# A change to a kernel

A Trainium2 kernel in Tile for eight cores. Each change is traced through the code before it is run; then its result is given, and at the end why.

## The inputs

From the reference program:

~~~python
D_MODEL = 1024
BATCH = 1
SEQ = 512
DEPTH = 1
GRID_W = 64
CTX_LEN = 256
N_HEADS = 4
D_KEY = D_MODEL // 2
D_VAL = D_MODEL
HEAD_K = D_KEY // N_HEADS
HEAD_V = D_VAL // N_HEADS
DECAY_RANK = 16
DECAY_TAU = 16.0
CHUNK = 64
D_CONV = D_MODEL
CONV_W = 3
D_FF = ((-(-8 * D_MODEL // 3)) + 255) // 256 * 256
EPS = 1e-6
IN_SPLITS = (D_KEY, D_KEY, D_VAL, D_VAL, 2 * DECAY_RANK, D_CONV, D_CONV, D_CONV, D_MODEL, D_MODEL)
N_IN = sum(IN_SPLITS)
kernel_name = "hybrid_gla_shortconv_dit_block"
_drawn_inputs = setup_float32
def setup_float32(seed: int = 0) -> dict:
    key = jax.random.key(0)
    ks = jax.random.split(key, 20)
    nrm = lambda k, shape, s: jax.random.normal(k, shape, jnp.float32) * s
    return {
        "x": nrm(ks[0], (BATCH, SEQ, D_MODEL), 1.0),
        "c": nrm(ks[1], (BATCH, D_MODEL), 1.0),
        "ctx": nrm(ks[2], (BATCH, CTX_LEN, D_MODEL), 1.0),
        "c_ctx": nrm(ks[3], (D_MODEL,), 1.0),
        "w_ada": nrm(ks[4], (DEPTH, D_MODEL, 6 * D_MODEL), 0.5 * D_MODEL ** -0.5),
        "b_ada": nrm(ks[5], (DEPTH, 6 * D_MODEL), 0.01),
        "g_mix": 1.0 + nrm(ks[6], (DEPTH, D_MODEL), 0.02),
        "w_in": nrm(ks[7], (DEPTH, D_MODEL, N_IN), D_MODEL ** -0.5),
        "w_dec_up": nrm(ks[8], (DEPTH, 2, DECAY_RANK, D_KEY), DECAY_RANK ** -0.5),
        "b_dec": nrm(ks[9], (DEPTH, 2, D_KEY), 0.1),
        "g_head": 1.0 + nrm(ks[10], (DEPTH, HEAD_V), 0.02),
        "w_gla_out": nrm(ks[11], (DEPTH, D_VAL, D_MODEL), D_VAL ** -0.5),
        "w_conv": nrm(ks[12], (DEPTH, CONV_W, D_CONV), CONV_W ** -0.5),
        "w_conv_out": nrm(ks[13], (DEPTH, D_CONV, D_MODEL), D_CONV ** -0.5),
        "w_mix_out": nrm(ks[14], (DEPTH, D_MODEL, D_MODEL), D_MODEL ** -0.5),
        "g_ffn": 1.0 + nrm(ks[15], (DEPTH, D_MODEL), 0.02),
        "w_ffn_in": nrm(ks[16], (DEPTH, D_MODEL, 2 * D_FF), D_MODEL ** -0.5),
        "w_ffn_out": nrm(ks[17], (DEPTH, D_FF, D_MODEL), D_FF ** -0.5),
        "g_final": 1.0 + nrm(ks[18], (D_MODEL,), 0.02),
    }
def setup_float32(seed=0):
    import zlib
    import numpy as np
    out = dict(_drawn_inputs(seed))
    spreads = {}
    factors = {'ctx': 14.554,
     'c_ctx': 22.611,
     'b_ada': 4.45,
     'g_mix': 6.622,
     'w_dec_up': 3.214,
     'b_dec': 64.0,
     'g_head': 176.717,
     'g_ffn': 64.0,
     'g_final': 23.818}
    for name, (base, spread) in spreads.items():
        noise = np.random.default_rng([zlib.crc32(name.encode()), seed]).standard_normal(out[name].shape)
        drawn = base * np.exp(spread * noise) if base else spread * noise
        out[name] = __import__('jax').numpy.asarray(drawn.astype(out[name].dtype))
    for name, factor in factors.items():
        out[name] = (out[name] * factor).astype(out[name].dtype)
    return out
def setup_inputs():
    return {k: jnp.asarray(v).astype(jnp.bfloat16) for k, v in setup_float32(0).items()}
~~~

## The kernel

This version passes the check below. Lines that stand in the diff are not repeated here, as marked.

~~~python
from contextlib import ExitStack
from concourse import mybir
import concourse.bass as bass
ACT = mybir.ActivationFunctionType
ALU = mybir.AluOpType
ENG = mybir.EngineType
BF = mybir.dt.bfloat16
F32 = mybir.dt.float32
U16 = mybir.dt.uint16
EPS = 1e-6
CORES = ("core_a", "core_b", "hbm")
HEAD = ("core_a", "core_b")
def input_shard_spec():
    return {
        "w_dec_up": (None, None, None, HEAD),
        "b_dec": (None, None, HEAD),
        "g_head": (None, "hbm"),
        "w_conv": (None, None, CORES),
        "w_gla_out": (None, None, CORES),
        "w_conv_out": (None, None, CORES),
        "w_mix_out": (None, None, CORES),
        "w_ffn_out": (None, CORES, None),
        "g_final": (("core_b", "hbm"),),
    }
def kernel(tc, ins, outs):
    nc = tc.nc
    out = outs[0]
    V, A, P, TE, SP = nc.vector, nc.scalar, nc.gpsimd, nc.tensor, nc.sync
    pid = SP.partition_id()
    pid_v = V.partition_id()
    with ExitStack() as es:
        sb = es.enter_context(tc.sbuf_pool(name="sb", bufs=1))
        ps = es.enter_context(tc.psum_pool(name="ps", bufs=1))
        TAGS = {"ot": "xs", "w1s": "xn", "pt": "hT", "on0": "wada1", "on1": "xc",
                "fa00": "ek0", "fa01": "eq0", "fa02": "ek1", "fa10": "eq1", "fa11": "wc", "fa12": "ekk1",
                "ccs": "ek0", "t1": "eq0", "u": "ek1", "uc": "eq1", "tga": "ekk1", "tgb": "ekk2", "gs": "sp",
                "chs": "wc", "u0": "wc", "rB0": "Sall0", "rB1": "Sall1"}
        def T(name, shape, dt=BF):
            return sb.tile(shape, dt, name=name, tag=TAGS.get(name, name))
        def PSUM(tag, n):
            def mk(name, shape=(128, 512), dt=F32):
                return ps.tile(list(shape), dt, name=name, tag=tag, bufs=n)
            return mk
        PA, PB, PC = PSUM("A", 4), PSUM("B", 2), PSUM("C", 2)
        mod1g = T("mod1g", [128, 8, 4], F32)
        mod2g = T("mod2g", [128, 8, 4], F32)
        convg = T("convg", [128, 8, 512])
        ogg = [T(f"ogg{i}", [128, 8, 256]) for i in range(2)]
        ssg = [T(f"ssg{i}", [128, 8, 2], F32) for i in range(2)]
        mgg = [T(f"mgg{i}", [128, 8, 256]) for i in range(2)]
        x1g = [T(f"x1g{i}", [128, 8, 256]) for i in range(2)]
        s1g = [T(f"s1g{i}", [128, 8, 2], F32) for i in range(2)]
        fssg = [T(f"fssg{i}", [128, 8, 1], F32) for i in range(2)]
        pg, fing = ogg, mgg
        shared = [mod1g, mod2g, convg, *ogg, *ssg, *mgg, *x1g, *s1g, *fssg]
        cc = es.enter_context(
            tc.collective(replica_groups=[list(range(8))], shared_outs=[t[:] for t in shared], sems=len(shared) + 4)
        )
        sems = iter(cc.sems)
        es.enter_context(tc.manual_schedule(engines={ENG.PE, ENG.Activation, ENG.DVE, ENG.Pool, ENG.SP}))
        def gather(dst, src, pat="R p f -> S p R f", kind="repeat"):
            sem = next(sems)
            inc = cc.remote_dma_broadcast_einops(dst[:], src, remote_sem=sem, **{kind: pat})
            cc.wait_inc(sem, inc, acquire=[dst[:]])
        def ld(t, ap, eng=SP):
            eng.dma_start(out=t, in_=ap)
        nhalf = T("nhalf", [128, 8], F32)
        P.memset(nhalf[:], -0.5)
        def rpow(o, i, eps, n):
            t = T("rp_" + str(len(rp_n)), [128, 8], F32)
            rp_n.append(0)
            P.tensor_scalar(t[:, 0:n], i, eps, None, ALU.add)
            P.tensor_tensor(o, t[:, 0:n], nhalf[:, 0:n], ALU.pow)
        rp_n = []
        par1 = T("par1", [16, 128])
        par2 = T("par2", [128, 128])
        wada1 = T("wada1", [128, 8, 256])
        xs = T("xs", [128, 4, 1024])
# ... lines 79 to 89 stand in the diff
        ld(par2[0:8, :], ins["g_mix"][0, :].rearrange("(k p) -> k p", p=128), A)
        ld(par2[8:56, :], ins["b_ada"][0, :].rearrange("(k p) -> k p", p=128), A)
        ident = T("ident", [128, 128])
        ones = T("ones", [128, 128])
        masks = T("masks", [128, 2, 64])
        inc = [T(f"inc{d}", [128, 2, 64]) for d in range(2)]
        Md = [T(f"Md{d}", [128, 2, 64]) for d in range(2)]
        Mu = [T(f"Mu{d}", [128, 128]) for d in range(2)]
        V.memset(ident[:], 0.0)
        V.memset(wup32[:], 0.0)
        V.memset(ones[:], 1.0)
        V.memset(masks[:], 1.0)
        for d in range(2):
            V.memset(inc[d][:], 0.0)
            for hf in range(2):
                V.memset(inc[d][64 * hf:64 * hf + 64, hf, :], 1.0)
            V.memset(Mu[d][:], 1.0)
        P.affine_select(out=ident[:], in_=ident[:], pattern=[[-1, 128]], compare_op=ALU.not_equal,
                        fill=1.0, base=0, channel_multiplier=1)
        for d in range(2):
            pt_, cm_ = (1, -1) if d == 0 else (-1, 1)
            for hf in range(2):
                sl = slice(64 * hf, 64 * hf + 64)
                P.affine_select(out=inc[d][sl, hf, :], in_=inc[d][sl, hf, :], pattern=[[pt_, 64]],
                                compare_op=ALU.is_ge, fill=0.0, base=0, channel_multiplier=cm_)
                P.affine_select(out=masks[sl, d, :], in_=masks[sl, d, :], pattern=[[pt_, 64]],
                                compare_op=ALU.is_ge, fill=0.0, base=0, channel_multiplier=cm_)
            P.affine_select(out=Mu[d][:], in_=Mu[d][:], pattern=[[-pt_, 128]], compare_op=ALU.is_gt, fill=0.0,
                            base=0, channel_multiplier=-cm_)
        rep = T("rep", [32, 4, 32])
        V.tensor_copy(rep[:], ident[0:32, 0:32].unsqueeze(1).to_broadcast([32, 4, 32]))
        for d in range(2):
            V.tensor_copy(Md[d][:], inc[d][:])
            for hf in range(2):
                sub = slice(64 * hf + 32 * d, 64 * hf + 32 * d + 32)
                V.tensor_scalar(Md[d][sub, hf, :], Md[d][sub, hf, :], -1.0, None, ALU.add)
                V.memset(Md[d][sub, hf, 31 + d:32 + d], 1.0)
        for d in range(2):
            ld(wup32[16 * d:16 * d + 16, 128 * d:128 * d + 128], ins["w_dec_up"][0, d, :, :])
        ld(par2[56:64, :], ins["g_ffn"][0, :].rearrange("(k p) -> k p", p=128))
        ld(par2[64:65, :], ins["g_head"][:, :])
        ld(par2[65:68, :], ins["w_conv"][0, :, :])
        ld(bd[:], ins["b_dec"][:, :, :].rearrange("o d k -> o (d k)"))
        cp = PC("cp", [128, 16], BF)
        TE.transpose(cp[:], par1[:], ident[0:16, 0:16])
        cth = T("cth", [128, 16], F32)
        cs = T("cs", [128, 2, 8])
# ... lines 137 to 143 stand in the diff
                TE.matmul(m1p[:, t, :], lhsT=wada1[:, k, t * 128:(t + 1) * 128], rhs=cs[:, :, k], start=(k == 0), stop=(k == 7))
# ... lines 145 to 150 stand in the diff
        ld(w_dd[:], w_in[0, :, 3072:3104].rearrange("(k p) n -> p k n", p=128))
        def win(t, start, n=128):
            ld(t, w_in[0, :, bass.ds(start, n)].rearrange("(k p) n -> p k n", p=128))
            return t
        hd = (pid // 2) * 128
        w_kv = T("w_kv", [128, 8, 256])
        win(w_kv[:, :, 0:128], hd + 512)
        w_q = T("w_q", [128, 8, 128])
        win(w_q[:], hd)
        win(w_kv[:, :, 128:256], pid * 128 + 1024)
        ws = {}
        for name, c0 in (("g", 2048), ("cc", 4128), ("ch", 5152), ("cb", 3104), ("ga", 6176), ("gb", 7200)):
            ws[name] = T("w_" + name, [128, 8, 128])
            win(ws[name][:], pid * 128 + c0)
            if name == "cb":
                wada2 = T("wada2", [128, 8, 512])
                ld(wada2[:], ins["w_ada"][0, :, bass.ds(pid * 512 + 2048, 512)].rearrange("(k p) n -> p k n", p=128))
        xown = T("xown", [128, 4, 128])
        ld(xown[:], ins["x"][0, :, bass.ds(pid * 128, 128)].rearrange("(t p) n -> p t n", p=128))
        wo = {}
        for name in ("w_conv_out", "w_gla_out", "w_mix_out"):
            wo[name] = T("s_" + name, [128, 8, 128])
            ld(wo[name][:], ins[name][0, :, :].rearrange("(k p) n -> p k n", p=128))
        w1 = T("w1", [128, 8, 2, 352])
        for half in range(2):
            ld(w1[:, :, half, :], ins["w_ffn_in"][0, :, bass.ds(pid * 352 + 2816 * half, 352)].rearrange("(k p) n -> p k n", p=128))
        w2 = T("w2", [128, 3, 1024])
        ld(w2[:, 0:2, :], ins["w_ffn_out"][0, 0:256, :].rearrange("(k p) n -> p k n", p=128))
# ... lines 179 to 233 stand in the diff
        V.tensor_tensor(Am[:], m1v[:, 8:16, :], b1p[:].unsqueeze(2).to_broadcast([128, 8, 2]), ALU.add)
        V.tensor_tensor(Am[:], Am[:], col("gmix", 0, 8).unsqueeze(2).to_broadcast([128, 8, 2]), ALU.mult)
        V.tensor_tensor(Bm[:], m1v[:, 0:8, :], col("bada", 0, 8).unsqueeze(2).to_broadcast([128, 8, 2]), ALU.add)
        hT = T("hT", [128, 8, 512])
# ... lines 238 to 244 stand in the diff
        def proj(pt, w, rhs, ks=range(8)):
            for k in ks:
# ... lines 247 to 253 stand in the diff
        bdr = bd[:].unsqueeze(1).to_broadcast([1, 2, 256])
        def zp_mm(j, mk):
            zp = mk(f"zp{j}", [128, 2, 256])
            TE.matmul(zp[:], lhsT=ones[0:1, :], rhs=bdr, start=True, stop=False)
            for t in range(2):
                tok = (2 * j + t) * 128
                TE.matmul(zp[:, t, :], lhsT=dds[:, tok:tok + 128], rhs=wup[:], start=False, stop=(t == 1))
            A.activation(sp[:, 2 * j:2 * j + 2, :, :].rearrange("p t d k -> p (t d k)"), zp[:].rearrange("p t n -> p (t n)"),
                         ACT.Softplus, scale=-1.0)
        I16 = 1.0 / 16.0
# ... lines 264 to 297 stand in the diff
        ctp = PC("ctp", [128, 2, 2, 128])
        for d in range(2):
            for t in range(2):
                more = t == d
                TE.matmul(ctp[:, d, t, :], lhsT=sp[:, t, d, :], rhs=Mu[d][:], start=True, stop=not more)
                if more:
                    TE.matmul(ctp[:, d, t, :], lhsT=sp[:, 1 - t, d, :], rhs=ones[:], start=False, stop=True)
        ek = [T(f"ek{d}", [128, 512], F32) for d in range(2)]
        eq = [T(f"eq{d}", [128, 512], F32) for d in range(2)]
        emid = [T(f"emid{d}", [128, 8], F32) for d in range(2)]
        edec = [T(f"edec{d}", [128, 8], F32) for d in range(2)]
        ke = [T(f"ke{d}", [128, 8, 64]) for d in range(2)]
        kk = [T(f"kk{d}", [128, 8, 64]) for d in range(2)]
        qe = [T(f"qe{d}", [128, 8, 64]) for d in range(2)]
        qi = [T(f"qi{d}", [128, 8, 64]) for d in range(2)]
        wc = T("wc", [128, 2, 256], F32)
        kkc = T("kkc", [128, 2, 256])
        vs = T("vs", [128, 6, 128])
        sT = T("sT", [128, 2, 4, 128])
        P.memset(sT[:], 0.0)
        kkT = T("kkT", [128, 2, 6, 128])
        def flat(t):
            return t[:].rearrange("p n c -> p (n c)")
        def v_proj(p, h, n):
# ... lines 322 to 331 stand in the diff
        vcp = kvc[:, 256:512].rearrange("p (t n) -> p t n", t=2)
        v_proj(vcp, hc, 2)
        lo, hi = slice(0, 32), slice(32, 64)
        scp = []
        for d in range(2):
            eqv = eq[d][:].rearrange("p (n c) -> p n c", c=64)
            ekv = ek[d][:].rearrange("p (n c) -> p n c", c=64)
            mc, oc = (31, 63) if d == 0 else (32, 0)
            A.activation(eq[d][:], flat(dfp[d]), ACT.Exp, scale=-I16)
            A.activation(ek[d][:], flat(dfp[d]), ACT.Exp, scale=I16)
            V.tensor_copy(emid[d][:], eqv[:, :, mc])
            V.tensor_tensor(edec[d][:], eqv[:, :, mc], eqv[:, :, oc], ALU.mult)
            V.memset(eqv[:, :, mc:mc + 1], 1.0)
# ... lines 345 to 354 stand in the diff
            P.tensor_tensor(qi[d][:], qe[d][:], emid[d][:].unsqueeze(2).to_broadcast([128, 8, 64]), ALU.mult)
        for d in range(2):
            sc = PC(f"scp{d}", [128, 4, 2, 64])
            qa, qb = (hi, lo) if d == 0 else (lo, hi)
            o0 = 32 * d
            for pr in range(4):
                TE.matmul(sc[:, pr, :, qa], lhsT=ke[d][:, 2 * pr:2 * pr + 2, :].rearrange("p a b -> p (a b)"), rhs=qe[d][:, 2 * pr:2 * pr + 2, qa],
                          start=True, stop=True)
                for hf in range(2):
                    n, b = 2 * pr + hf, 64 * hf
# ... lines 365 to 371 stand in the diff
                TE.transpose(kt[:, 2 + t, :], kk[d][:, 2 * t:2 * t + 2, :].rearrange("p n c -> p (n c)"), ident[:])
            if d == 0:
                A.copy(kkT[:, d, :, :], kt[:])
# ... lines 375 to 386 stand in the diff
        for d in range(2):
# ... lines 388 to 401 stand in the diff
        proj(chp, ws["ch"], hT)
        def state(step):
            for d in range(2):
                n = step if d == 0 else 7 - step
                V.scalar_tensor_tensor(Sall[d][:, step + 1, :], Sall[d][:, step, :], edec[d][:, n:n + 1], kvt[(d, step)], ALU.mult, ALU.add)
        def select(d):
            qa, qb = (hi, lo) if d == 0 else (lo, hi)
            o0 = 32 * d
            for hf in range(2):
                b = 64 * hf
                for rows, q in ((slice(b, b + 64), qa), (slice(b + o0, b + o0 + 32), qb)):
                    nr = rows.stop - rows.start
                    V.copy_predicated(sT[rows, d, :, b + q.start:b + q.stop], masks[rows, d, q].unsqueeze(1).to_broadcast([nr, 4, 32]).bitcast(U16),
                                      scp[d][rows, :, hf, q])
        select(0)
        select(1)
        for step in range(4):
            state(step)
        for d in range(2):
            A.copy(Sb[d][:, 0:4, :], Sall[d][:, 0:4, :])
        for step in range(4, 7):
            state(step)
        A.activation(sg[:], gp[:], ACT.Silu)
        for d in range(2):
            A.copy(Sb[d][:, 4:8, :], Sall[d][:, 4:8, :])
        gh16 = T("gh16", [128, 1], F32)
        V.tensor_scalar(gh16[:], col("ghead"), 16.0, None, ALU.mult)
# ... lines 429 to 434 stand in the diff
            for j in range(2):
                pr = 2 * h2 + j
                for d in range(2):
                    TE.matmul(op[:, 2 * j:2 * j + 2, :], lhsT=vs[:, 2 + pr, :], rhs=sT[:, d, pr, :], start=(j == 0 and d == 0), stop=False)
            for n in range(4 * h2, 4 * h2 + 4):
                i = n - 4 * h2
                for d in range(2):
                    TE.matmul(op[:, i, :], lhsT=Sb[d][:, n if d == 0 else 7 - n, :], rhs=qi[d][:, n, :], start=False, stop=(i == 3 and d == 1))
            opf = flat(op)
            osq = T(f"osq{h2}", [128, 256])
            A.activation(osq[:], opf, ACT.Square)
            V.scalar_tensor_tensor(og[h2][:], opf, gh16[:], sg[:, h2 * 256:(h2 + 1) * 256], ALU.mult, ALU.mult)
            gather(ogg[h2], og[h2][:])
            ssp = PB(f"ssp{h2}", [128, 2])
            for t in range(2):
                TE.matmul(ssp[:, t:t + 1], lhsT=osq[:, t * 128:(t + 1) * 128], rhs=ones[:, 0:1], start=True, stop=True)
# ... lines 451 to 485 stand in the diff
        rhs_ = {}
        def rpre(i):
            hs = T(f"hs{i}", [128, 4, 2], F32)
            rh = T(f"rh{i}", [128, 4, 2])
            sv = ssg[i][:].rearrange("p (h v) t -> p h v t", v=2)
            V.tensor_tensor(hs[:], sv[:, :, 0, :], sv[:, :, 1, :], ALU.add)
            for hh in range(2):
                hv = slice(2 * hh, 2 * hh + 2)
                P.tensor_tensor(rh[:, hv, :], hs[:, hv, :], nhalf[:, 0:4].rearrange("p (a b) -> p a b", a=2), ALU.pow)
            rhs_[i] = rh
        def rnorm(i):
            rh = rhs_[i]
            rB = T(f"rB{i}", [128, 4, 256])
            on = T(f"on{i}", [128, 8, 256])
            for hh in range(2):
                rp = PB(f"rp{i}{hh}", [128, 2, 2, 128])
                for j in range(2):
                    for t in range(2):
                        TE.matmul(rp[:, j, t, :], lhsT=rh[:, 2 * hh + j, t:t + 1].to_broadcast([128, 128]), rhs=ident[:], start=True, stop=True)
                A.copy(rB[:, 2 * hh:2 * hh + 2, :], rp[:].rearrange("p j t n -> p j (t n)"))
                for h in range(2 * hh, 2 * hh + 2):
                    V.tensor_tensor(on[:, 2 * h:2 * h + 2, :], ogg[i][:, 2 * h:2 * h + 2, :],
                                    rB[:, h, :].unsqueeze(1).to_broadcast([128, 2, 256]), ALU.mult)
            return on
        def gla_out(i, on):
            sl = slice(256 * i, 256 * i + 256)
            ygp = PA(f"ygp{i}", [128, 256])
            proj(ygp, wo["w_gla_out"], on)
            mg = T(f"mg{i}", [128, 256], F32)
            V.scalar_tensor_tensor(mg[:], tg["ga"][:, sl], 1.0, ygp[:], ALU.add, ALU.mult)
            V.tensor_tensor(mgb[i][:], mg[:], t1[:, sl], ALU.add)
            gather(mgg[i], mgb[i][:])
        MT = [(0, 128), (128, 256), (256, 352)]
        w1s = T("w1s", [128, 8, 2, 352])
        gs = T("gs", [128, 2, 512])
        def scale_w1(ks):
            for k in ks:
                V.tensor_scalar(w1s[:, k, :, :], w1[:, k, :, :], A2[:, k:k + 1], None, ALU.mult)
        def scale_w2(ms):
# ... lines 525 to 534 stand in the diff
        gla_out(0, on0)
        on1 = rnorm(1)
        gla_out(1, on1)
        m2 = T("m2", [128, 32], F32)
        V.tensor_tensor(m2[:], mod2g[:].rearrange("p r t -> p (r t)"), col("bada", 16, 32), ALU.add)
        gt1 = T("gt1", [128, 1], F32)
        V.tensor_scalar(gt1[:], m2[:, bass.ds(pid_v, 1)], 0.5, None, ALU.mult)
        sh2b = T("sh2b", [128, 8])
        V.tensor_copy(sh2b[:], m2[:, 8:16])
        gt2b = T("gt2b", [128, 8])
# ... lines 545 to 556 stand in the diff
            mxp = PA(f"mxp{i}", [128, 256])
            proj(mxp, wo["w_mix_out"], mgg[i])
            x1 = T(f"x1_{i}", [128, 256])
            V.scalar_tensor_tensor(x1[:], mxp[:], gt1[:], xoT[:, sl], ALU.mult, ALU.add)
            gather(x1g[i], x1[:])
            xq = T(f"xq{i}", [128, 256])
            A.activation(xq[:], x1[:], ACT.Square)
            s1p = PC(f"s1p{i}", [128, 2])
            for t in range(2):
                TE.matmul(s1p[:, t:t + 1], lhsT=xq[:, t * 128:(t + 1) * 128], rhs=ones[:, 0:1], start=True, stop=True)
# ... lines 567 to 584 stand in the diff
            s1 = T(f"s1_{i}", [128, 2], F32)
            V.tensor_reduce(s1[:], s1g[i][:].rearrange("p r t -> p t r"), axis=mybir.AxisListType.X, op=ALU.add)
            rr = T(f"rr{i}", [128, 2], F32)
            P.tensor_tensor(rr[:], s1[:], nhalf[:, 0:2], ALU.pow)
            r1p = PC(f"r1p{i}", [128, 2, 128])
            for t in range(2):
                TE.matmul(r1p[:, t, :], lhsT=rr[:, t:t + 1].to_broadcast([128, 128]), rhs=identf[:], start=True, stop=True)
            r1 = T(f"r1_{i}", [128, 256], F32)
            A.copy(r1[:], flat(r1p))
            r1s[i] = r1
            x1o[i] = T(f"x1o{i}", [128, 2, 128])
            V.tensor_copy(x1o[i][:], x1g[i][:, bass.ds((pid_v % 4) * 2, 2), bass.ds((pid_v // 4) * 128, 128)])
        def ffn1(i, m):
            sl = slice(256 * i, 256 * i + 256)
            a, b = MT[m]
            n = b - a
            fp = PA(f"fp{i}{m}", [128, 2, 256])
            for half in range(2):
                for k in range(8):
                    TE.matmul(fp[0:n, half, :], lhsT=w1s[:, k, half, a:b], rhs=x1g[i][:, k, :], start=(k == 0), stop=(k == 7))
            if m == 0 and i == 0:
                ffn_norm(0)
                ffn_norm(1)
            fa = T(f"fa{i}{m}", [128, 2, 256], F32)
            V.tensor_tensor(fa[0:n], fp[0:n], r1s[i][0:n, :].unsqueeze(1).to_broadcast([n, 2, 256]), ALU.mult)
            fs = T(f"fs{i}{m}", [128, 256])
            A.activation(fs[0:n], fa[0:n, 0, :], ACT.Silu, bias=bf[0:n, 0, m:m + 1])
            V.scalar_tensor_tensor(f[0:n, m, sl], fa[0:n, 1, :], bf[0:n, 1, m:m + 1], fs[0:n], ALU.add, ALU.mult)
        pt = T("pt", [128, 2, 8, 256])
        def ffn2(i):
            for t in range(2):
                tok = 256 * i + 128 * t
                for ch in range(2):
                    pp2 = PA(f"pp{i}{t}{ch}")
                    for m, (a, b) in enumerate(MT):
                        n = b - a
                        TE.matmul(pp2[:], lhsT=f[0:n, m, tok:tok + 128], rhs=w2[0:n, m, ch * 512:(ch + 1) * 512], start=(m == 0), stop=(m == 2))
                    dst = pt[:, i, 4 * t + 2 * ch:4 * t + 2 * ch + 2, :].rearrange("p a b -> p (a b)")
                    if ch == 0:
                        A.copy(dst, pp2[:])
                    else:
                        V.tensor_copy(dst, pp2[:])
            gather(pg[i], pt[:, i, :, :], pat="R p S f -> S p R f", kind="rearrange")
        def total(i):
            xf = PB(f"xf{i}", [128, 256])
            for j in range(2):
                TE.matmul(xf[:, j * 128:(j + 1) * 128], lhsT=x1o[i][:, j, :], rhs=ident[:], start=(j == 0), stop=False)
            for s in range(8):
# ... lines 633 to 642 stand in the diff
            V.tensor_reduce(fs2[:], fssg[i][:].rearrange("p (t c) o -> p t (c o)", c=4), axis=mybir.AxisListType.X, op=ALU.add)
            rf = T(f"rf{i}", [128, 2], F32)
            rpow(rf[:], fs2[:], 1024.0 * EPS, 2)
# ... lines 646 to 655 stand in the diff
        ffn1(1, 2)
        total(0)
        ffn2(1)
        final(0)
        total(1)
        final(1)
~~~

## The check

Each version is built for the chip and then run in the instruction-level simulator with its race detector on. The run must end, and the outputs must be finite and agree with the reference within bounds. A version can fail by a data race, a semaphore race, a deadlock, NaN or inf, wrong values, a read of memory that it has not written, or a refusal by the build. The simulator fills memory that was never written with NaN and refuses most reads of bytes that still belong to an earlier tile. Tile gives a tile its slot at its first write; tiles of one tag take their slots in the order in which the code first writes them, while other ready work may be reordered; a deadlock over slots is found when the kernel is built.

## Change 1, to the kernel above

~~~diff
--- before.py
+++ after.py
@@ -79,11 +79,11 @@
         xc = T("xc", [128, 2, 1024])
         wup32 = T("wup32", [32, 256])
         bd = T("bd", [1, 256])
-        ld(wada1[:], ins["w_ada"][0, :, bass.ds(pid * 256, 256)].rearrange("(k p) n -> p k n", p=128))
         ld(par1[0:8, :], ins["c"][0, :].rearrange("(k p) -> k p", p=128), A)
         ld(par1[8:16, :], ins["c_ctx"][:].rearrange("(k p) -> k p", p=128), A)
         for tt in range(4):
             ld(xs[:, tt, :], ins["x"][0, tt * 128:(tt + 1) * 128, :])
+        ld(wada1[:], ins["w_ada"][0, :, bass.ds(pid * 256, 256)].rearrange("(k p) n -> p k n", p=128))
         ld(xc[:], ins["ctx"][0, :, :].rearrange("(t p) n -> p t n", p=128))
         PROW = {"gmix": 0, "bada": 8, "gffn": 56, "ghead": 64, "wconv": 65}
         NPAR = 68
@@ -137,7 +137,51 @@
         A.activation(cth[:], cp[:], ACT.Tanh, scale=0.5)
         V.scalar_tensor_tensor(cs[:].rearrange("p a b -> p (a b)"), cth[:], 1.0, cp[:], ALU.add, ALU.mult)
         warm = T("warm", [128, 1], F32)
-        A.activation(warm[:], ones[:, 0:1], ACT.Softplus)
+        junk = T("junk", [128, 256])
+        ssx = T("ssx", [128, 6], F32)
+        rx = T("rx", [128, 6], F32)
+        xn = T("xn", [128, 6, 1024])
+        xtp = [PA(f"xtp{j}", [128, 2, 512], BF) for j in range(4)]
+        xcp = []
+        def srct(i):
+            return xs[:, i, :] if i < 4 else xc[:, i - 4, :]
+        def stat(i):
+            if i in (0, 1, 3, 5):
+                A.activation(xn[:, i, :], srct(i), ACT.Square, accum_out=ssx[:, i:i + 1])
+            else:
+                V.scalar_tensor_tensor(xn[:, i, :], srct(i), 1.0, srct(i), ALU.mult, ALU.mult, accum_out=ssx[:, i:i + 1])
+            rpow(rx[:, i:i + 1], ssx[:, i:i + 1], 1024.0 * EPS, 1)
+        def norm(i):
+            V.tensor_scalar(xn[:, i, :], srct(i), rx[:, i:i + 1], 32.0, ALU.mult, ALU.mult)
+        def trans(i):
+            for k in range(8):
+                dst = xtp[k // 2][:, k % 2, i * 128:(i + 1) * 128] if i < 4 else xcp[k // 4][:, k % 4, (i - 4) * 128:(i - 3) * 128]
+                TE.transpose(dst, xn[:, i, k * 128:(k + 1) * 128], ident[:])
+        def heat(n):
+            hp = PC("heat")
+            for _ in range(n):
+                TE.matmul(hp[:], lhsT=ident[:], rhs=wada1[:, 0:2, :].rearrange("p a b -> p (a b)"), start=True, stop=True)
+        wupp = PC("wupp", [128, 256])
+        TE.matmul(wupp[:], lhsT=rep[:].rearrange("p a b -> p (a b)"), rhs=wup32[:], start=True, stop=True)
+        wup = T("wup", [128, 256])
+        pp = PC("pp", [128, 128], BF)
+        TE.transpose(pp[:, 0:NPAR], par2[0:NPAR, :], ident[0:NPAR, 0:NPAR])
+        pcol = T("pcol", [128, NPAR], F32)
+        def col(name, i=0, n=1):
+            return pcol[:, PROW[name] + i:PROW[name] + i + n]
+        stat(0)
+        stat(1)
+        stat(2)
+        norm(0)
+        trans(0)
+        norm(1)
+        trans(1)
+        stat(3)
+        A.copy(pcol[:], pp[:, 0:NPAR])
+        A.copy(wup[:], wupp[:])
+        norm(2)
+        trans(2)
+        norm(3)
         m1p = PC("m1p", [128, 2, 2])
         for t in range(2):
             for k in range(8):
@@ -145,6 +189,7 @@
         m1s = T("m1s", [128, 4], F32)
         V.tensor_scalar(m1s[:], m1p[:].rearrange("p a b -> p (a b)"), 0.5, None, ALU.mult)
         gather(mod1g, m1s[:])
+        trans(3)
         w_in = ins["w_in"]
         w_dd = T("w_dd", [128, 8, 32])
         P.memset(w_dd[0:1, 0, 0:1], 0.0)
@@ -179,55 +224,17 @@
         ld(w2[0:96, 2, :], ins["w_ffn_out"][0, 256:352, :])
         gfin = T("gfin", [128, 256])
         ld(gfin[:], ins["g_final"][:].partition_broadcast(128))
-        junk = T("junk", [128, 256])
-        ssx = T("ssx", [128, 6], F32)
-        rx = T("rx", [128, 6], F32)
-        xn = T("xn", [128, 6, 1024])
-        xtp = [PA(f"xtp{j}", [128, 2, 512], BF) for j in range(4)]
-        xcp = []
-        def srct(i):
-            return xs[:, i, :] if i < 4 else xc[:, i - 4, :]
-        def stat(i):
-            if i in (0, 1, 3, 4, 5):
-                A.activation(xn[:, i, :], srct(i), ACT.Square, accum_out=ssx[:, i:i + 1])
-            else:
-                V.scalar_tensor_tensor(xn[:, i, :], srct(i), 1.0, srct(i), ALU.mult, ALU.mult, accum_out=ssx[:, i:i + 1])
-            rpow(rx[:, i:i + 1], ssx[:, i:i + 1], 1024.0 * EPS, 1)
-        def norm(i):
-            V.tensor_scalar(xn[:, i, :], srct(i), rx[:, i:i + 1], 32.0, ALU.mult, ALU.mult)
-        def trans(i):
-            for k in range(8):
-                dst = xtp[k // 2][:, k % 2, i * 128:(i + 1) * 128] if i < 4 else xcp[k // 4][:, k % 4, (i - 4) * 128:(i - 3) * 128]
-                TE.transpose(dst, xn[:, i, k * 128:(k + 1) * 128], ident[:])
-        wpp = PC("wpp")
-        for _ in range(9):
-            TE.matmul(wpp[:], lhsT=ident[:], rhs=wada1[:, 0:2, :].rearrange("p a b -> p (a b)"), start=True, stop=True)
-        wupp = PC("wupp", [128, 256])
-        TE.matmul(wupp[:], lhsT=rep[:].rearrange("p a b -> p (a b)"), rhs=wup32[:], start=True, stop=True)
-        wup = T("wup", [128, 256])
-        pp = PC("pp", [128, 128], BF)
-        TE.transpose(pp[:, 0:NPAR], par2[0:NPAR, :], ident[0:NPAR, 0:NPAR])
-        pcol = T("pcol", [128, NPAR], F32)
-        def col(name, i=0, n=1):
-            return pcol[:, PROW[name] + i:PROW[name] + i + n]
-        stat(0)
-        stat(1)
-        stat(2)
-        norm(0)
-        trans(0)
-        norm(1)
-        trans(1)
-        stat(3)
-        V.tensor_copy(pcol[:], pp[:, 0:NPAR])
-        V.tensor_copy(wup[:], wupp[:])
+        xcp.extend(PB(f"xcp{j}", [128, 4, 256], BF) for j in range(2))
+        stat(5)
+        stat(4)
+        A.activation(warm[:], ones[:, 0:1], ACT.Softplus)
+        heat(4)
         b1p = T("b1p", [128, 8], F32)
         V.tensor_scalar(b1p[:], col("bada", 8, 8), 1.0, None, ALU.add)
-        norm(2)
-        trans(2)
-        norm(3)
-        trans(3)
-        stat(4)
-        stat(5)
+        norm(5)
+        trans(5)
+        norm(4)
+        trans(4)
         m1v = mod1g[:].rearrange("p r (t c) -> p (r t) c", c=2)
         Am = T("Am", [128, 8, 2], F32)
         Bm = T("Bm", [128, 8, 2], F32)
@@ -238,7 +245,7 @@
         hc = T("hc", [128, 8, 256])
         for k in range(8):
             pin = xtp[k // 2][:, k % 2, :]
-            if k % 2 == 0 or k == 7:
+            if k < 4:
                 V.tensor_scalar(hT[:, k, :], pin, Am[:, k, 0:1], Bm[:, k, 0:1], ALU.mult, ALU.add)
             else:
                 A.activation(hT[:, k, :], pin, ACT.Identity, scale=Am[:, k, 0:1], bias=Bm[:, k, 0:1])
@@ -247,7 +254,7 @@
                 TE.matmul(pt[:], lhsT=w[:, k, :], rhs=rhs[:, k, :], start=(k == 0), stop=(k == 7))
         dds = T("dds", [128, 768])
         def dd_proj(p, h):
-            for i, k in enumerate((0, 2, 4, 6, 7, 1, 3, 5)):
+            for i, k in enumerate((0, 4, 1, 2, 5, 3, 6, 7)):
                 j = i % 4
                 TE.matmul(p[32 * j:32 * j + 32, :], lhsT=w_dd[:, k, :], rhs=h[:, k, :], start=(i < 4), stop=(i >= 4))
         sp = T("sp", [128, 6, 2, 128])
@@ -264,34 +271,24 @@
         ddp = PC("ddp")
         dd_proj(ddp, hT)
         A.copy(dds[:, 256:768], ddp[:])
-        norm(4)
-        norm(5)
+        for k in range(8):
+            V.tensor_scalar(hc[:, k, :], xcp[k // 4][:, k % 4, :], Am[:, k, 1:2], Bm[:, k, 1:2], ALU.mult, ALU.add)
         kp = PA("kp")
         proj(kp, w_kv[:, :, 0:128], hT, range(0, 3))
-        zp_mm(1, PB)
-        zp_mm(2, PB)
-        xcp.extend(PB(f"xcp{j}", [128, 4, 256], BF) for j in range(2))
-        trans(4)
-        trans(5)
-        for k in range(8):
-            pin = xcp[k // 4][:, k % 4, :]
-            if k in (2, 5, 7):
-                A.activation(hc[:, k, :], pin, ACT.Identity, scale=Am[:, k, 1:2], bias=Bm[:, k, 1:2])
-            else:
-                V.tensor_scalar(hc[:, k, :], pin, Am[:, k, 1:2], Bm[:, k, 1:2], ALU.mult, ALU.add)
+        zp_mm(1, PA)
+        zp_mm(2, PA)
         proj(kp, w_kv[:, :, 0:128], hT, range(3, 8))
-        qp = PA("qp")
-        proj(qp, w_q, hT, range(0, 3))
         ddc = PC("ddc", [128, 256])
         dd_proj(ddc, hc)
         V.tensor_copy(dds[:, 0:256], ddc[:])
-        proj(qp, w_q, hT, range(3, 6))
+        qp = PA("qp")
+        proj(qp, w_q, hT, range(0, 3))
         zp_mm(0, PC)
         A.activation(warm[:], ones[:, 0:1], ACT.Exp)
-        proj(qp, w_q, hT, range(6, 8))
+        proj(qp, w_q, hT, range(3, 8))
         dfp = []
         for d in range(2):
-            p = PA(f"df{d}", [128, 4, 128])
+            p = PB(f"df{d}", [128, 4, 128])
             for t in range(4):
                 TE.matmul(p[:, t, :], lhsT=sp[:, 2 + t, d, :], rhs=Md[d][:].rearrange("p a b -> p (a b)"), start=True, stop=True)
             dfp.append(p)
@@ -322,10 +319,9 @@
             for t in range(n):
                 for k in range(8):
                     TE.matmul(p[:, t, :], lhsT=h[:, k, t * 128:(t + 1) * 128], rhs=w_kv[:, k, 128:256], start=(k == 0), stop=(k == 7))
-        vp = PB("vp", [128, 4, 128])
+        vp = PA("vp", [128, 4, 128])
         v_proj(vp, hT, 4)
-        V.tensor_copy(vs[:, 2:6, :], vp[:])
-        kvc = PB("kvc", [128, 512])
+        kvc = PA("kvc", [128, 512])
         kcp = kvc[:, 0:256]
         for k in range(8):
             TE.matmul(kcp, lhsT=w_kv[:, k, 0:128], rhs=hc[:, k, :], start=(k == 0), stop=(k == 7))
@@ -345,10 +341,11 @@
             V.scalar_tensor_tensor(flat(qe[d]), qp[:], 128.0 ** -0.5, eq[d][:], ALU.mult, ALU.mult)
             V.memset(ekv[:, :, mc:mc + 1], 1.0)
             V.tensor_tensor(flat(ke[d]), kp[:], ek[d][:], ALU.mult)
-            (V if d == 0 else P).tensor_tensor(kk[d][:], ke[d][:], eqv[:, :, oc:oc + 1].to_broadcast([128, 8, 64]), ALU.mult)
+            V.tensor_tensor(kk[d][:], ke[d][:], eqv[:, :, oc:oc + 1].to_broadcast([128, 8, 64]), ALU.mult)
             if d == 1:
                 A.activation(wc[:].rearrange("p a b -> p (a b)"), ctp[:].rearrange("p d t n -> p (d t n)"), ACT.Exp, scale=-I16)
                 V.tensor_tensor(kkc[:], kcp.unsqueeze(1).to_broadcast([128, 2, 256]), wc[:], ALU.mult)
+                A.copy(vs[:, 2:6, :], vp[:])
                 A.copy(vs[:, 0:2, :], vcp)
                 A.activation(warm[:], ones[:, 0:1], ACT.Silu)
         for d in range(2):
@@ -365,7 +362,7 @@
                     TE.matmul(sc[b + o0:b + o0 + 32, pr, hf, qb], lhsT=ke[d][:, n, qb], rhs=qe[d][:, n, qb], start=True, stop=True)
             scp.append(sc)
         for d in range(2):
-            kt = PA(f"kTp{d}", [128, 6, 128], BF)
+            kt = PB(f"kTp{d}", [128, 6, 128], BF)
             for t in range(2):
                 TE.transpose(kt[:, t, :], kkc[:, d, t * 128:(t + 1) * 128], ident[:])
             for t in range(4):
@@ -375,12 +372,10 @@
             else:
                 V.tensor_copy(kkT[:, d, :, :], kt[:])
         ccp = PA("ccp")
-        proj(ccp, ws["cc"], hT)
-        ccs = T("ccs", [128, 512], F32)
-        A.copy(ccs[:], ccp[:])
+        proj(ccp, ws["cc"], hT, range(0, 3))
         Sall = [T(f"Sall{d}", [128, 8, 128], F32) for d in range(2)]
         Sb = [T(f"Sb{d}", [128, 8, 128]) for d in range(2)]
-        s0p = PB("s0p", [128, 2, 128])
+        s0p = PC("s0p", [128, 2, 128])
         for d in range(2):
             for t in range(2):
                 TE.matmul(s0p[:, d, :], lhsT=kkT[:, d, t, :], rhs=vs[:, t, :], start=(t == 0), stop=(t == 1))
@@ -388,14 +383,17 @@
             A.copy(Sall[d][:, 0, :], s0p[:, d, :])
         kvt = {}
         for d in range(2):
-            kvp = [mk(f"kv{d}{hf}", [128, 4, 128]) for hf, mk in ((0, PA), (1, PA if d == 0 else PB))]
+            kvp = [mk(f"kv{d}{hf}", [128, 4, 128]) for hf, mk in ((0, PA if d == 0 else PB), (1, PA if d == 0 else PB))]
             for pr in range(4) if d == 0 else range(3, -1, -1):
                 for hf in range(2):
                     n = 2 * pr + hf
                     sl = slice(64 * hf, 64 * hf + 64)
                     TE.matmul(kvp[hf][:, pr, :], lhsT=kkT[sl, d, 2 + pr, :], rhs=vs[sl, 2 + pr, :], start=True, stop=True)
                     kvt[(d, n if d == 0 else 7 - n)] = kvp[hf][:, pr, :]
-        gp = PA("gp")
+        proj(ccp, ws["cc"], hT, range(3, 8))
+        ccs = T("ccs", [128, 512], F32)
+        A.copy(ccs[:], ccp[:])
+        gp = PC("gp")
         proj(gp, ws["g"], hT)
         sg = T("sg", [128, 512], F32)
         chp = PA("chp")
@@ -429,6 +427,9 @@
         u = T("u", [128, 8, 64], F32)
         uc = T("uc", [128, 8, 64], F32)
         V.tensor_tensor(flat(u), chp[:], ccs[:], ALU.mult)
+        V.tensor_scalar(flat(uc), flat(u), col("wconv", 1), None, ALU.mult)
+        V.scalar_tensor_tensor(uc[:, :, 1:64], u[:, :, 0:63], col("wconv", 0), uc[:, :, 1:64], ALU.mult, ALU.add)
+        V.scalar_tensor_tensor(uc[:, :, 0:63], u[:, :, 1:64], col("wconv", 2), uc[:, :, 0:63], ALU.mult, ALU.add)
         og = [T(f"og{i}", [128, 256]) for i in range(2)]
         for h2 in range(2):
             op = PC(f"op{h2}", [128, 4, 64])
@@ -451,35 +452,19 @@
             ssr = T(f"ssr{h2}", [128, 2], F32)
             V.tensor_scalar(ssr[:], ssp[:], 128.0 * EPS, None, ALU.add)
             gather(ssg[h2], ssr[:])
-        u0 = T("u0", [128, 8, 64], F32)
-        A.mul(flat(uc), flat(u), col("wconv", 1))
-        A.mul(flat(u0), flat(u), col("wconv", 0))
-        P.tensor_tensor(uc[:, :, 1:64], u0[:, :, 0:63], uc[:, :, 1:64], ALU.add)
+        identf = T("identf", [128, 128], F32)
+        V.tensor_scalar(identf[:], ident[:], 32.0, None, ALU.mult)
         cbp = PA("cbp")
         proj(cbp, ws["cb"], hT)
-        V.scalar_tensor_tensor(uc[:, :, 0:63], u[:, :, 1:64], col("wconv", 2), uc[:, :, 0:63], ALU.mult, ALU.add)
         cm = T("cm", [128, 512])
         V.tensor_tensor(cm[:], cbp[:], flat(uc), ALU.mult)
         gather(convg, cm[:])
         tg = {}
-        for name in ("ga", "gb"):
+        def gate(name):
             p = PA(name + "p")
             proj(p, ws[name], hT)
             tg[name] = T("t" + name, [128, 512], F32)
             A.activation(tg[name][:], p[:], ACT.Tanh, scale=0.5)
-        m2p = PB("m2p", [128, 4])
-        for t in range(4):
-            for k in range(8):
-                TE.matmul(m2p[:, t:t + 1], lhsT=wada2[:, k, t * 128:(t + 1) * 128], rhs=cs[:, 0, k:k + 1], start=(k == 0), stop=(k == 7))
-        m2s = T("m2s", [128, 4], F32)
-        V.tensor_scalar(m2s[:], m2p[:], 0.5, None, ALU.mult)
-        xop = PC("xop", [128, 4, 128], BF)
-        for t in range(4):
-            TE.transpose(xop[:, t, :], xown[:, t, :], ident[:])
-        xoT = T("xoT", [128, 512])
-        A.copy(xoT[:], flat(xop))
-        identf = T("identf", [128, 128], F32)
-        V.tensor_scalar(identf[:], ident[:], 32.0, None, ALU.mult)
         t1 = T("t1", [128, 512], F32)
         mgb = [T(f"mgb{i}", [128, 256]) for i in range(2)]
         rpbs = {}
@@ -525,10 +510,23 @@
             for m in ms:
                 n = MT[m][1] - MT[m][0]
                 V.tensor_tensor(w2[0:n, m, :], w2[0:n, m, :], gs[0:n, :, :].rearrange("p a b -> p (a b)"), ALU.mult)
+        gate("ga")
         rpre(0)
         rpre(1)
+        m2p = PC("m2p", [128, 4])
+        for t in range(4):
+            for k in range(8):
+                TE.matmul(m2p[:, t:t + 1], lhsT=wada2[:, k, t * 128:(t + 1) * 128], rhs=cs[:, 0, k:k + 1], start=(k == 0), stop=(k == 7))
+        m2s = T("m2s", [128, 4], F32)
+        V.tensor_scalar(m2s[:], m2p[:], 0.5, None, ALU.mult)
         gather(mod2g, m2s[:])
         on0 = rnorm(0)
+        gate("gb")
+        xop = PC("xop", [128, 4, 128], BF)
+        for t in range(4):
+            TE.transpose(xop[:, t, :], xown[:, t, :], ident[:])
+        xoT = T("xoT", [128, 512])
+        A.copy(xoT[:], flat(xop))
         ycp = PA("ycp")
         proj(ycp, wo["w_conv_out"], convg)
         V.scalar_tensor_tensor(t1[:], tg["gb"][:], 1.0, ycp[:], ALU.add, ALU.mult)
@@ -545,12 +543,21 @@
         V.tensor_copy(gt2b[:], m2[:, 24:32])
         A2 = T("A2", [128, 8], F32)
         V.scalar_tensor_tensor(A2[:], m2[:, 16:24], 1.0, col("gffn", 0, 8), ALU.add, ALU.mult)
-        scale_w1(range(0, 3))
         for hh in range(2):
             gr = PB(f"gr{hh}", [128, 4, 128])
             for j in range(4):
                 TE.matmul(gr[:, j, :], lhsT=gt2b[:, 4 * hh + j:4 * hh + j + 1].to_broadcast([128, 128]), rhs=ident[:], start=True, stop=True)
             A.copy(gs[:, hh, :], flat(gr))
+        bfp = PC("bfp", [128, 2, 3])
+        for half in range(2):
+            for m, (a, b) in enumerate(MT):
+                for k in range(8):
+                    TE.matmul(bfp[0:b - a, half, m:m + 1], lhsT=w1[:, k, half, a:b], rhs=sh2b[:, k:k + 1], start=(k == 0), stop=(k == 7))
+        bf = T("bf", [128, 2, 3], F32)
+        A.copy(bf[:, :, 0:2], bfp[:, :, 0:2])
+        A.copy(bf[0:96, :, 2:3], bfp[0:96, :, 2:3])
+        scale_w1(range(0, 8))
+        heat(2)
         x1s = []
         for i in range(2):
             sl = slice(256 * i, 256 * i + 256)
@@ -567,18 +574,9 @@
             s1r = T(f"s1r{i}", [128, 2], F32)
             V.tensor_scalar(s1r[:], s1p[:], 128.0 * EPS, None, ALU.add)
             gather(s1g[i], s1r[:])
-            if i == 0:
-                scale_w1(range(3, 6))
-            else:
-                scale_w1(range(6, 8))
-        bfp = PC("bfp", [128, 2, 3])
-        for half in range(2):
-            for m, (a, b) in enumerate(MT):
-                for k in range(8):
-                    TE.matmul(bfp[0:b - a, half, m:m + 1], lhsT=w1[:, k, half, a:b], rhs=sh2b[:, k:k + 1], start=(k == 0), stop=(k == 7))
-        bf = T("bf", [128, 2, 3], F32)
-        A.copy(bf[:, :, 0:2], bfp[:, :, 0:2])
-        A.copy(bf[0:96, :, 2:3], bfp[0:96, :, 2:3])
+            if i == 1:
+                scale_w2(range(3))
+        heat(5)
         f = T("f", [128, 3, 512])
         r1s, x1o = {}, {}
         def ffn_norm(i):
@@ -633,10 +631,10 @@
                 TE.matmul(xf[:], lhsT=ident[:], rhs=pg[i][:, s, :], start=False, stop=(s == 7))
             xg = T(f"xg{i}", [128, 256])
             fss = T(f"fss{i}", [128, 1], F32)
+            A.activation(junk[:], xf[:], ACT.Square, accum_out=fss[:])
             V.tensor_tensor(xg[:], xf[:], gfin[:], ALU.mult)
-            A.activation(junk[:], xf[:], ACT.Square, accum_out=fss[:])
+            gather(fssg[i], fss[:])
             gather(fing[i], xg[:])
-            gather(fssg[i], fss[:])
         ot = T("ot", [128, 4, 1024])
         def final(i):
             fs2 = T(f"fs2{i}", [128, 2], F32)
@@ -646,10 +644,9 @@
             for t in range(2):
                 tt = 2 * i + t
                 V.tensor_scalar(ot[:, tt, :], fing[i][:, 4 * t:4 * t + 4, :].rearrange("p a b -> p (a b)"), rf[:, t:t + 1], 32.0, ALU.mult, ALU.mult)
-                ld(out[0, tt * 128:(tt + 1) * 128, :], ot[:, tt, :])
+                ld(out[0, tt * 128:(tt + 1) * 128, :], ot[:, tt, :], SP if t == 0 or i == 0 else A)
         for m in range(3):
             ffn1(0, m)
-            scale_w2([m])
         ffn1(1, 0)
         ffn2(0)
         ffn1(1, 1)
~~~

### Trace

1. Hunks in order.
 - H1 moves the `wada1` load behind the four `xs` loads on SP.
 - H2 moves `junk`, `ssx`, `rx`, `xn`, `xtp`, `stat`, `norm`, `trans` ahead of `m1p`. It adds `heat(n)`, which uses PSUM tag C and reads `ident` and `wada1`. `stat(4)` goes from ScalarE to VectorE, and the `pcol` and `wup` copies go to ScalarE.
 - H3 puts `trans(3)` after the `mod1g` gather.
 - H4 removes `wpp`, creates `xcp0`/`xcp1` (tag B) early, adds `heat(4)`, and runs 5 before 4.
 - H5 and H6 change the engine split of `hT` and the k order of `dd_proj`.
 - H7 puts `zp1`, `zp2` on tag A and `df0`, `df1` on tag B.
 - H8 to H12 move `vp`, `kvc` to A, `kTp` to B, `s0p` and `gp` to C, split `ccp`, and move `kv10` from A to B.
 - H13 and H14 rewrite the conv on VectorE, make `gate`, and move `identf`.
 - H15 moves `m2p`, `xop` and the gates.
 - H16 and H17 move `bfp` and `scale_w1`, add `heat(2)`, `heat(5)`, and move `scale_w2`.
 - H18 to H20 swap the `fssg` and `fing` gathers, send one output load through ScalarE, and drop `scale_w2([m])`.

2. Are H1 and H2 in a workable order? C tiles by first write: `cp`, `wupp`, `pp`, `m1p`, `heat`. `pp` needs `cp` back, whose readers `cth` and `cs` come earlier. `m1p` needs `wupp` back through `A.copy(wup[:], wupp[:])`. That copy sits on ScalarE behind Squares that need only `xs`. TensorE reaches `m1p` after `trans(2)`, and nothing on ScalarE up to that copy waits for it. The first `heat` needs `pp`, freed by `A.copy(pcol[:], pp[:, 0:NPAR])`. These close.

3. Does every new name have a writer? `NPAR` and `PROW` stand above H2. `xcp` is an empty list until `xcp.extend`, and only `trans(5)` and `trans(4)` index it, as `xcp[k // 4]` with k 0..7, giving entries 0 and 1. `xn` rows 4 and 5 are written by `stat` and then `norm` before the transposes. Closed by the H4 lines themselves.

4. Does `dd_proj` still accumulate correctly? Order (0,4,1,2,5,3,6,7): i 0..3 start in the four 32-partition groups j 0..3, and i 4..7 add with stop. Each j receives two k values and all eight appear once. The groups lie in different quadrants; the Trainium skill's PSUM page makes the bit clearing per bank and quadrant, so one start does not wipe another.

5. Do the middle PSUM moves block? A by first write: `xtp0..3`, `kp`, `zp1`, `zp2`, `qp`, `vp`, `kvc`, `ccp`, `kv00`, `kv01`, `chp`. `vp` takes the slot of `kp`, last read by `ke[1]` on VectorE. That needs `ek[1]`, hence `df1`, which TensorE wrote before `vp`. The vs copy from `vp` is on ScalarE, so VectorE does not need `vp` before `ke[1]`. `kv00` follows `qp`; `kv01` follows `vp`, freed by `A.copy(vs[:, 2:6, :], vp[:])`. B: `xcp0`, `xcp1`, `df0`, `df1`, `kTp0`, `kTp1`, `kv10`, `kv11`, each freed by an earlier evacuation. `s0p` and `gp` need slots of tag C, both held by `scp0` and `scp1`, whose readers `select(0)` and `select(1)` need neither. These close on the printed lines.

6. Does the gather count still fit? One each for mod1g, convg and mod2g, and two each for ogg, ssg, mgg, x1g, s1g, pg, fing and fssg: 3 + 16 = 19. `len(shared) + 4` is 15 + 4 = 19. Swapping `fssg` with `fing` exchanges which semaphore each takes, identically on every core, and leaves the count as it is.

7. Are the `heat` operands live at all three calls? The matmul is `TE.matmul(hp[:], lhsT=ident[:], rhs=wada1[:, 0:2, :]...)`, with 2 × 256 = 512 columns into one bank. At `heat(4)`, `wada1` has been loaded and used by `m1p`. `heat(2)` and `heat(5)` come after `gla_out(0, on0)`.
 What shares the slot? `TAGS` holds `"on0": "wada1"`, and `sb` has `bufs=1`. `rnorm(0)` makes `on = T(f"on{i}", [128, 8, 256])`, name "on0", so it takes the tag and single slot of `wada1`. Before the change, the last printed `wada1` reads were the `m1p` matmuls and the `wpp` loop, both long before `rnorm(0)`.

8. Follow the orders.
 - VectorE: `V.tensor_tensor(on[:, 2 * h:2 * h + 2, :], ogg[i]...)` with i=0, h=0 is the first write of `on0`. It needs the slot, so it waits for the release of `wada1`, and that release depends on every accessor of `wada1`.
 - The accessors now include the two matmuls of `heat(2)` and the five of `heat(5)`, seven later reads.
 - TensorE: `gla_out(0, on0)` runs `proj(ygp, wo["w_gla_out"], on)`, whose k=0 matmul reads `on0`. In written order this stands before `heat(2)`.
 - `manual_schedule` lists PE and DVE, so TensorE cannot pass `heat(2)` over the `ygp` matmuls.
 
 The cycle is: `on0` write waits for `wada1` release; release waits for `heat(2)` and `heat(5)`; those stand behind the `ygp` matmuls; those wait for `on0`.

9. Could another route open it? Even letting `heat(2)` run early would leave `heat(5)`, which stands behind `mxp0`, and `mxp0` needs `mgg[0]`, sent by `gla_out(0)` from `on0`. No second buffer exists for the tag. So the cycle does not hang on TensorE order alone. Were `wada1` released earlier instead, the heat reads would touch bytes belonging to `on0`; that is the weaker alternative.

10. Remaining places. `heat` has no reader of its PSUM tile, so its tag C slot frees after its matmuls. `scale_w2(range(3))` comes after `gs` is filled and before `ffn2`. `bfp` reads `w1` and `sh2b`, both written above it. In `total`, `junk` and `xg` only change order. The output load on ScalarE's queue is an ordinary DMA. Nothing here is met sooner.

11. Weighing: the slot cycle on `wada1`/`on0` is present on every schedule and is a matter of slots, so the build should find it before any value is computed. A refused stale read ranks behind it. The forecast is a deadlock.

Verdict before the run: it deadlocks (chance of passing: 3 in 100).

### Result

The version deadlocked.

~~~text
concourse.bass_interp.DeadlockException: Deadlock detected!
Tile on0_835 (needed by I-842, InstTensorTensor from kernel.py::492) is waiting for a slot of tag 'wada1' of pool 'sb' (bufs=1); all of that tag's slots are held by wada1_128.
If the tiles on a line above must be live at the same time, raise bufs= for their tag or give some of them another tag.
Core 0, ins I-843, InstTensorTensor from kernel.py::492 deadlocked waiting for instruction I-842, InstTensorTensor from kernel.py::492 to start in instruction I-843
Core 0, ins I-850, InstTensorTensor from kernel.py::492 deadlocked waiting for instruction I-843, InstTensorTensor from kernel.py::492 to start in instruction I-850
Core 0, ins I-879, InstTensorScalarPtr from kernel.py::532 deadlocked waiting for instruction I-851, InstTensorTensor from kernel.py::492 to start in instruction I-879
Core 0, ins I-881, InstMatmult from kernel.py::254 deadlocked waiting for instruction I-842, InstTensorTensor from kernel.py::492 to complete in instruction I-881
Core 0, ins I-882, InstMatmult from kernel.py::254 deadlocked waiting for instruction I-842, InstTensorTensor from kernel.py::492 to complete in instruction I-882
Core 0, ins I-882, InstMatmult from kernel.py::254 deadlocked waiting for instruction I-881, InstMatmult from kernel.py::254 to start in instruction I-882
Core 0, ins I-883, InstMatmult from kernel.py::254 deadlocked waiting for instruction I-882, InstMatmult from kernel.py::254 to start in instruction I-883
Core 0, ins I-884, InstMatmult from kernel.py::254 deadlocked waiting for instruction I-
~~~

## Trying a fix

Steps 7 and 8 found it: on0_835, needed by I-842, waits for the tag 'wada1' slot held by wada1_128, while I-881, a ygp matmul, waits for I-842. The repair must free every heat call from wada1; broadcasting ident does so without more SBUF.

~~~diff
--- before.py
+++ after.py
@@ -159,7 +159,7 @@
                 TE.transpose(dst, xn[:, i, k * 128:(k + 1) * 128], ident[:])
         def heat(n):
-            hp = PC("heat")
+            hp = PC("heat", [128, 4, 128])
             for _ in range(n):
-                TE.matmul(hp[:], lhsT=ident[:], rhs=wada1[:, 0:2, :].rearrange("p a b -> p (a b)"), start=True, stop=True)
+                TE.matmul(hp[:], lhsT=ident[:], rhs=ident[:].unsqueeze(1).to_broadcast([128, 4, 128]), start=True, stop=True)
         wupp = PC("wupp", [128, 256])
         TE.matmul(wupp[:], lhsT=rep[:].rearrange("p a b -> p (a b)"), rhs=wup32[:], start=True, stop=True)
~~~

The last reads of wada1 become the m1p matmuls, so its slot frees before on0 is written. The broadcast has the form of bdr, its 4 x 128 columns fill one bank, and ident keeps its own tag. SBUF and gather counts stay the same. The remaining risk is a later slot cycle or race that the deadlock hid; the printed PSUM orders show none. Chance of passing: 88 in 100.

The patched version passed the check.

The run confirms that nothing else stops this version in the check; the patched version was not run on a chip. The patch cures the fault and keeps all three `heat` calls. "The repair must free every heat call from wada1" is too strong: `heat(4)` stands before `rnorm(0)` and could keep `wada1`, and a tag of its own for `on0` would mend it too, if SBUF has room.

## Why change 1 failed

The deciding rule is one slot per tag, held until the tile's last access. The single slot comes from `TAGS` and `bufs=1`; that a tile is released only after all its accesses is how Tile works. Before the change the `m1p` and `wpp` matmuls read `wada1`, and both stood well before `rnorm(0)`, so `on0` could take the slot.

On a chip. The build stops while the instructions are being ordered, so no program exists and nothing reaches a chip.

The trace in hindsight. The forecast was right, and by the real cause: steps 7 and 8 decided it, with the right counts (512 columns, seven later reads).

Step 1's "H18 to H20" is false: the diff has 19 hunks, and the last two hold those edits.

Step 3's "only `trans(5)` and `trans(4)` index it" is false: the `hc` loop, which H7 rewrites, also reads `xcp[k // 4]`. It stands after `xcp.extend` and after both transposes, so the step's conclusion holds.

Step 9's "So the cycle does not hang on TensorE order alone" does not follow from its reason, since "stands behind `mxp0`" is TensorE order. What supports it is tag C, where `s1p0` and `s1p1` are first written before the tile of `heat(5)`.

Step 5's "`vp` takes the slot of `kp`" rests on a guess of slot rotation; `zp1` and `zp2` are freed earlier by Softplus. Step 2's "`m1p` needs `wupp` back" is the same guess: ScalarE copies `pcol` out of `pp` before it copies `wup`, so the slot of `pp` is free first. "The first `heat` needs `pp`", "`kv00` follows `qp`" and "`kv01` follows `vp`" name their slots by the same guess.

The result settles step 9's alternative: the slot stayed held, so no stale read arose. The patched version passed with the PSUM moves of steps 2 and 5 unchanged, so they do not deadlock.

To carry over. When a helper that reads a tile is called again later, check in the tag table which tile takes over that slot, and whether any new call waits, by its engine's order or through other engines, for an instruction that needs that later tile.
